# A change to a kernel

A Trainium2 kernel in raw Bass. Each change is traced through the code before it is run; then its result is given, and at the end why.

## The inputs

From the reference program:

~~~python
D_MODEL = 1024
BATCH = 1
SEQ = 256
DEPTH = 2
CONV_CH = 512
CONV_K = 3
GLA_HEADS = 4
GLA_DK = 64
GLA_DV = 128
GLA_KW = GLA_HEADS * GLA_DK
GLA_VW = GLA_HEADS * GLA_DV
GLA_RANK = 16
GLA_TAU = 16.0
GLA_CHUNK = 64
N_BRANCH = 2
IN_SIZES = (CONV_CH, CONV_CH, CONV_CH, GLA_KW, GLA_KW, GLA_VW, GLA_VW, GLA_RANK, D_MODEL, D_MODEL)
IN_COLS = 3 * CONV_CH + 2 * GLA_KW + 2 * GLA_VW + GLA_RANK + 2 * D_MODEL
D_FF = 2816
N_EXPERTS = 8
TOP_K = 2
D_FF_EXPERT = 3584
N_DENSE = (DEPTH + 1) // 2
N_MOE = DEPTH // 2
EPS = 1e-6
kernel_name = "hybrid_conv_gla_moe_block"
_drawn_inputs = setup_inputs
def setup_inputs(seed: int = 0) -> dict:
    key = jax.random.key(seed)
    ks = jax.random.split(key, 24)
    f32 = jnp.float32
    def nrm(k, shape, fan_in):
        return jax.random.normal(k, shape, f32) * (fan_in ** -0.5)
    def gain(k, shape):
        return 1.0 + 0.02 * jax.random.normal(k, shape, f32)
    return {
        "x": jax.random.normal(ks[0], (BATCH, SEQ, D_MODEL), f32),
        "ln1_g": gain(ks[1], (DEPTH, D_MODEL)),
        "w_in": nrm(ks[2], (DEPTH, D_MODEL, IN_COLS), D_MODEL),
        "w_a2": nrm(ks[3], (DEPTH, GLA_RANK, GLA_KW), GLA_RANK),
        "b_a": 0.1 * jax.random.normal(ks[4], (DEPTH, GLA_KW), f32),
        "conv_w": nrm(ks[5], (DEPTH, CONV_K, CONV_CH), CONV_K),
        "gla_norm_g": gain(ks[6], (DEPTH, GLA_DV)),
        "w_branch": nrm(ks[7], (DEPTH, N_BRANCH, CONV_CH, D_MODEL), CONV_CH),
        "w_out": nrm(ks[8], (DEPTH, D_MODEL, D_MODEL), D_MODEL),
        "ln2_g": gain(ks[9], (DEPTH, D_MODEL)),
        "ffn_w_gate": nrm(ks[10], (N_DENSE, D_MODEL, D_FF), D_MODEL),
        "ffn_w_up": nrm(ks[11], (N_DENSE, D_MODEL, D_FF), D_MODEL),
        "ffn_w_down": nrm(ks[12], (N_DENSE, D_FF, D_MODEL), D_FF),
        "w_router": nrm(ks[13], (N_MOE, D_MODEL, N_EXPERTS), D_MODEL),
        "moe_w_gate": nrm(ks[14], (N_MOE, N_EXPERTS, D_MODEL, D_FF_EXPERT), D_MODEL),
        "moe_w_up": nrm(ks[15], (N_MOE, N_EXPERTS, D_MODEL, D_FF_EXPERT), D_MODEL),
        "moe_w_down": nrm(ks[16], (N_MOE, N_EXPERTS, D_FF_EXPERT, D_MODEL), D_FF_EXPERT),
        "final_g": gain(ks[17], (D_MODEL,)),
    }
def setup_inputs(seed=0):
    import zlib
    import numpy as np
    out = dict(_drawn_inputs(seed))
    spreads = {}
    factors = {}
    for name, (base, spread) in spreads.items():
        noise = np.random.default_rng([zlib.crc32(name.encode()), seed]).standard_normal(out[name].shape)
        drawn = base * np.exp(spread * noise) if base else spread * noise
        out[name] = __import__('jax').numpy.asarray(drawn.astype(out[name].dtype))
    for name, factor in factors.items():
        out[name] = (out[name] * factor).astype(out[name].dtype)
    return out
~~~

## The kernel

This version passes the check below. Parts that the changes do not touch are left out, as marked.

~~~python
from contextlib import ExitStack
import numpy as np
import concourse.bass as bass
from concourse import mybir
F32 = mybir.dt.float32
F32R = mybir.dt.float32r
I32 = mybir.dt.int32
F16 = mybir.dt.float16
ALU = mybir.AluOpType
ACT = mybir.ActivationFunctionType
AX = mybir.AxisListType
P = 128
D = 1024
SEQ = 256
TB = SEQ // P
KT = D // P
# ... lines 17 to 22 left out
DV = 128
# ... lines 24 to 28 left out
L = 64
NCH = SEQ // L
FF = 2816
# ... lines 32 to 40 left out
H = 6
# ... lines 42 to 55 left out
UNIT_NAMES = (["alow"] + [w[0] for w in WIN[2:]] + [f"ya{n}" for n in range(4)] + [f"yb{n}" for n in range(4)]
              + [f"wo{n}" for n in range(4)])
UNIT = {name: n for n, name in enumerate(UNIT_NAMES)}
UNIT_BANK = {"v0": 4, "v1": 5, **{name: n % 4 for n, name in enumerate(UNIT_NAMES)}}
# ... lines 60 to 62 left out
STEPS = FF // 256
# ... lines 64 to 97 left out
K_ID, K_PW = 0, 128
# ... lines 99 to 125 left out
def trunk(nc, x_d, ln1_d, w_in_d, w_al_d, w_a2_d, small_d, gla_g_d, w_br_d, w_out_d, ln2_d, fg_d, fu_d, fd_d,
          w_r_d, eg_d, eu_d, ed_d, fin_d, const_d, out_d):
    with ExitStack() as ctx:
        def sb(name, shape, dt=F32):
            return ctx.enter_context(nc.sbuf_tensor(name, shape, dt))
        def sem(name):
            return ctx.enter_context(nc.semaphore(name))
        bank = [ctx.enter_context(nc.psum_tensor(f"bank{n}", [P, 512], F32)) for n in range(8)]
# ... lines 134 to 144 left out
        xt_hi = sb("xt_hi", [P, KT, SEQ], F32R)
        xt_lo = sb("xt_lo", [P, KT, SEQ], F32R)
# ... lines 147 to 149 left out
        fh_hi, fh_lo = (area[:, n * 1024:(n + 1) * 1024].rearrange("p (s k t) -> p s k t", s=2, k=2) for n in (0, 1))
# ... lines 151 to 186 left out
        al_raw = carve(3072, DEPTH, KT, RANK)
        one_row = carve(3072 + DEPTH * KT * RANK, P)[0:1, :]
        al = carve(10248, SEQ)
        KEPT = WORK - 4096
        assert KEPT >= max(R * CHUNK, 12808)
        hn = carve(KEPT, TB, D)
        gate = carve(KEPT, 2, KT, SEQ)
        sg = carve(KEPT + 2048, 512)
        hf = carve(KEPT + 2560, 2, 512)
        rt = carve(KEPT + 3584, 512)
        lt = hf[0:NE, 0, 0:SEQ]
        ex = carve(WORK_SLOTS * CHUNK, GROUPS, KT, 32)
# ... lines 199 to 226 left out
        ident = const[:, K_ID:K_ID + P]
        ones = const[:, K_ONE:K_ONE + P]
        params_in = sem("params_in")
        base_in, mix_in = sem("base_in"), sem("mix_in")
        x_in = [sem("x_in0"), sem("x_in1")]
        gain_in, gain_spread = sem("gain_in"), sem("gain_spread")
        al_in, al_hi, al_lo, al_full = (sem(n) for n in ("al_in", "al_hi", "al_lo", "al_full"))
        raw_in = [sem(f"raw_in{n}") for n in range(R)]
        moe_in = [sem(f"moe_in{n}") for n in range(RING)]
        half_used = sem("half_used")
        hi_done, lo_done, piece_used = sem("hi_done"), sem("lo_done"), sem("piece_used")
        turned = sem("turned")
        y_full = sem("y_full")
        x_new = sem("x_new")
        sq_done, hn_done = sem("sq_done"), sem("hn_done")
        sq_half, ms_done, rs_done, oms_done, ors_done = (
            sem(n) for n in ("sq_half", "ms_done", "rs_done", "oms_done", "ors_done"))
        th_done, tl_done = sem("th_done"), sem("tl_done")
        dve_step, act_step, pool_step = sem("dve_step"), sem("act_step"), sem("pool_step")
        al_done, z_full, z_read, abs_done, log_done, b_done = (sem(n) for n in (
            "al_done", "z_full", "z_read", "abs_done", "log_done", "b_done"))
        q_done, k_done, v_done, xc_done, silu_done, gate_done, gs_done = (sem(n) for n in (
            "q_done", "k_done", "v_done", "xc_done", "silu_done", "gate_done", "gs_done"))
        eb_done, expo_done, exp_done, qk_done, kd_made, qi_done = (sem(n) for n in (
            "eb_done", "expo_done", "exp_done", "qk_done", "kd_made", "qi_done"))
        kdt_full, kdt_done, inc_full, st_done, sc_full, sc_done, o_full, o_sq, yb_done = (sem(n) for n in (
            "kdt_full", "kdt_done", "inc_full", "st_done", "sc_full", "sc_done", "o_full", "o_sq", "yb_done"))
        o_part = sem("o_part")
# ... lines 255 to 260 stand in the diff
                             "rank_full", "routed", "init_done"))
        rank_read, lt_done = sem("rank_read"), sem("lt_done")
        perm_done, gather_full, ex_done, pt_done = (sem(n) for n in (
            "perm_done", "gather_full", "ex_done", "pt_done"))
        keys_turned, keys_copied = sem("keys_turned"), sem("keys_copied")
        hn_out, keys_out, keys_in, rows_sum, rows_done, fetch_in = (sem(n) for n in (
            "hn_out", "keys_out", "keys_in", "rows_sum", "rows_done", "fetch_in"))
        esg_done, ehf_done, eh_done = (sem(n) for n in ("esg_done", "ehf_done", "eh_done"))
        ey_h, ey_l, scat_full, scat_done = (sem(n) for n in (
            "ey_h", "ey_l", "scat_full", "scat_done"))
        stored = sem("stored")
        def turns(ap, parts=2):
# ... lines 273 to 278 stand in the diff
            return ap.rearrange("p m (b a) -> p m b a", b=2)
        def later(ap, size):
            return ap.rearrange("p (n s m) -> p n s m", s=2, m=size)[:, :, 1, :]
        def unit_read(l, name):
            kind, n = (name, 0) if name in ("alow", "q", "k") else (name[:2], int(name[2:]))
            if name in ("alow", "q", "k"):
                return {"alow": al_done, "q": q_done, "k": k_done}[name], l + 1
            if kind in ("xc", "gc", "gb", "go"):
                return {"xc": xc_done, "gc": gc_done, "gb": ya_made, "go": silu_done}[kind], 2 * l + n + 1
            if kind in ("ga", "gr"):
                return gate_done, 8 * l + 4 * (kind == "gr") + n + 1
            return {"ya": pa_done, "yb": pb_done}[kind], 4 * l + n + 1
        NORM_TURNED = [N_TURNED * (n // 2) + 6 * (n % 2) for n in range(4)]
        block = ctx.enter_context(nc.Block())
        @block.sync
        def _(sp):
            def load(c, src, wait=None):
                if wait is not None:
                    sp.wait_ge(lo_done, wait)
                elif c >= R:
                    sp.wait_ge(lo_done, 2 * (c - R) + 2)
# ... lines 300 to 309 left out
            load(0, rows(w_in_d[0], 0, KT, WIN[0][1], 256))
            sp.dma_start(x[:, 1, :], x_d[0, P:2 * P, :]).then_inc(x_in[1], 16)
            load(1, rows(w_in_d[0], 0, KT, WIN[1][1], 256))
            for l in range(DEPTH):
                c = MIX_BASE[l] // 2
                for n, (_, col) in enumerate(WIN):
                    if l == 0 and n < 2:
                        continue
                    load(c + n, rows(w_in_d[l], 0, KT, col, 256))
# ... lines 319 to 328 left out
                if l == 0:
                    c = FFN_BASE // 2
                    load(c, rows(fg_d[0], 0, KT, 0, 256))
                    load(c + 1, rows(fu_d[0], 0, KT, 0, 256))
                    with sp.Fori(0, (STEPS - 1) // 2) as r:
# ... lines 334 to 342 left out
                    load(c + 3 * STEPS - 1, rows(fd_d[0], 2 * (STEPS - 1), 2, 0, D))
                    load_gain(2, ln1_d[1])
            def load_item(i, e, free):
                def put(n, size, src):
                    free(n)
# ... lines 348 to 353 left out
                for s in range(ESTEPS):
                    for w, first in ((eg_d, G_AT[s]), (eu_d, U_AT[s])):
                        for k in range(KT):
# ... lines 357 to 361 left out
            def free_main(i, n):
# ... lines 363 to 365 left out
                elif m < RING:
                    sp.wait_ge(lo_done, 2 * (MOE_BASE // 2 - R + m - WORK_SLOTS) + 2)
# ... lines 368 to 382 left out
            for n in range(2 * TB):
                t, cols = n // 2, slice(512 * (n % 2), 512 * (n % 2) + 512)
                sp.wait_ge(hn_done, 4 * 4 + n + 1)
                sp.dma_start(out_d[0, t * P:(t + 1) * P, cols], hn[:, t, cols]).then_inc(stored, 16)
            sp.wait_ge(stored, 16 * 2 * TB)
        @block.scalar
        def _(act):
# ... lines 390 to 395 left out
            def split(q, turn=None, used=None):
                c = q // 2
                if q % 2 == 0:
                    act.wait_ge(raw_in[c % R], 16 * (c // R + 1) if turn is None else turn)
                if used is not None:
                    act.wait_ge(piece_used, used)
                elif q >= H:
                    act.wait_ge(piece_used, q - H + 1)
                src = raw(c % R, q % 2 * PIECE, PIECE)
                nc.scalar.copy(w_hi[:, q % H, :], src).then_inc(hi_done, 1)
            def until(q):
                while cur[0] < min(q, MOE_BASE):
                    n = cur[0]
                    split(n)
                    cur[0] += 1
            def full(l, name):
                act.wait_ge(piece_used, MIX_BASE[l] + UNIT_PIECES[name])
                return bank[UNIT_BANK[name]]
            def norm_squares(n, parts, done=0):
                for p in parts:
# ... lines 416 to 421 left out
                    cols = slice(512 * (p % 2), 512 * (p % 2) + 512)
# ... lines 423 to 430 left out
            for l in range(DEPTH):
# ... lines 432 to 434 left out
                if l == 0:
                    norm_squares(0, (0, 1))
                    until(1)
                    norm_transposed(0, (0,))
                    until(2)
                    norm_transposed(0, (1,))
                    until(3)
                    norm_squares(0, (2, 3))
                    until(4)
                    act.wait_ge(al_in, 16)
                    nc.scalar.copy(al_both[:, :, :, 0:RANK], al_raw).then_inc(al_hi, 1)
                    norm_transposed(0, (2, 3))
                    until(H)
                else:
                    norm_squares(2, range(4))
                    norm_transposed(2, (0, 1))
                    until(base + H)
                    norm_transposed(2, (2, 3))
                def value(n, l=l):
                    src = full(l, f"v{n}")
                    nc.scalar.copy(halves(v[:, :, 256 * n:256 * n + 256]), unturned(src[:, :], TB)).then_inc(v_done, 1)
# ... lines 456 to 466 left out
                nc.scalar.mul(halves(qT[:, :, :]), unturned(src[:, :], HP), DK ** -0.5).then_inc(q_done, 1)
                after(3)
                src = full(l, "k")
                nc.scalar.copy(halves(kT[:, :, :]), unturned(src[:, :], HP)).then_inc(k_done, 1)
                for n in range(2):
                    after(4 + n)
                    src = full(l, f"xc{n}")
                    nc.scalar.copy(halves(cv[:, 2 * n:2 * n + 2, :]), unturned(src[:, :], 2)).then_inc(xc_done, 1)
# ... lines 475 to 480 left out
                nc.scalar.copy(ya_hi[:, :, :], cv[:, :, :]).then_inc(ya_h, 1)
                for n in range(2):
                    after(10 + n)
                    src = full(l, f"go{n}")
                    nc.scalar.activation(halves(gs[:, :, 256 * n:256 * n + 256]), unturned(src[:, :], TB), ACT.Silu
                                         ).then_inc(silu_done, 1)
                for n in range(8):
                    after(12 + n)
                    if n == 1:
                        act.wait_ge(kdt_full, l + 1)
                        nc.scalar.copy(kd[:, :, :, :], bank[7][:, :].rearrange("p (b h n) -> p b h n", b=TB, h=HP)
# ... lines 492 to 494 left out
                    nc.scalar.activation(halves(gate[:, n // 4, 2 * (n % 4):2 * (n % 4) + 2, :]),
                                         unturned(src[:, :], 2), ACT.Sigmoid).then_inc(gate_done, 1)
# ... lines 497 to 503 left out
                for n in range(2):
                    act.wait_ge(turned, N_TURNED * l + 4 + n + 1)
                    nc.scalar.copy(yb_hi[:, 2 * n:2 * n + 2, :],
                                   bank[4 + n][:, :].rearrange("p (b t) -> p b t", b=2)).then_inc(yt_h, 1)
                for n in range(2):
                    after(22 + n)
                    for m in range(2):
                        act.wait_ge(mg_made, 4 * l + 2 * n + m + 1)
                        kk = 4 * n + 2 * m
                        nc.scalar.copy(xt_hi[:, kk:kk + 2, :], gate[:, 1, kk:kk + 2, :]).then_inc(mg_h, 1)
                until(base + MIX_PIECES + H - 4)
                norm_squares(2 * l + 1, (0, 1))
                until(base + MIX_PIECES + H - 3)
                norm_squares(2 * l + 1, (2,))
                norm_transposed(2 * l + 1, (0,))
                norm_squares(2 * l + 1, (3,))
                norm_transposed(2 * l + 1, (1, 2, 3))
                until(base + MIX_PIECES + H)
                if l == 0:
# ... lines 523 to 534 stand in the diff
                            def loop_split(lo, hi, first=first):
                                for n in range(lo, hi):
                                    q = first + H + n
                                    split(q, turn=16 * r + 16 * (q // 2 // R + 1), used=12 * r + q - H + 1)
                            loop_split(0, 2)
                            act.wait_ge(piece_used, 12 * r + first + 2)
                            nc.scalar.activation(sg[:, :], bank[0][:, :], ACT.Silu).then_inc(sg_done, 1)
                            loop_split(2, 4)
                            act.wait_ge(hf_done, 2 * r + s + 2)
                            nc.scalar.copy(fh_hi[:, 1 - s, :, :],
                                           hf[:, 1 - s, :].rearrange("p (k t) -> p k t", k=2)).then_inc(fh_h, 1)
                            loop_split(4, 6)
                    cur[0] = q0 + 4 + 6 * (STEPS - 1) + H
                    until(q0 + FFN_PIECES + H - 2)
            act.wait_ge(dif_done, 1)
            nc.scalar.activation(rt[:, 64:66], rt[:, 66:68], ACT.Exp).then_inc(pex_done, 1)
            def output_split(used):
                act.wait_ge(half_used, used)
                nc.scalar.copy(ys_hi[:, 0:512], bank[6][:, :]).then_inc(ey_h, 1)
                nc.scalar.copy(ys_hi[:, 512:768], bank[7][:, 0:256]).then_inc(ey_h, 1)
            act.wait_ge(routed, 1)
            n_items = act.value_load(items[0:1, 0:1], min_val=NE, max_val=MAX_ITEMS)
            with act.Fori(0, n_items) as i:
                def gate_silu(s):
                    act.wait_ge(half_used, ITEM * i + G_AT[s] + KT + 1)
                    if s:
                        act.wait_ge(eh_done, ESTEPS * i + s)
                    for g in range(GROUPS):
                        nc.scalar.activation(by_row(msg[:, g, :]), by_pair(bank[g]), ACT.Silu).then_inc(esg_done, 1)
# ... lines 564 to 569 left out
        def _(dve):
# ... lines 571 to 576 left out
            def split(q, done=None):
                dve.wait_ge(hi_done, q + 1 if done is None else done)
                src = raw(q // 2 % R, q % 2 * PIECE, PIECE)
                nc.vector.tensor_tensor(w_lo[:, q % H, :], src, w_hi[:, q % H, :].bitcast(F32),
                                        ALU.subtract).then_inc(lo_done, 1)
            def until(q):
                while cur[0] < min(q, MOE_BASE):
                    n = cur[0]
                    split(n)
                    cur[0] += 1
            def full(l, name):
                dve.wait_ge(piece_used, MIX_BASE[l] + UNIT_PIECES[name])
                return bank[UNIT_BANK[name]]
            def first_square(n, t):
                dve.wait_ge(sq_done, 4 * n + 2 * t + 1)
                nc.vector.tensor_scalar(ms[:, t:t + 1], ss[:, 2 * t:2 * t + 1], 1.0 / D, EPS, ALU.mult, ALU.add
                                        ).then_inc(sq_half, 1)
            def mean_square(n, t):
                dve.wait_ge(sq_half, 2 * n + t + 1)
                dve.wait_ge(sq_done, 4 * n + 2 * t + 2)
                nc.vector.scalar_tensor_tensor(out=ms[:, t:t + 1], in0=ss[:, 2 * t + 1:2 * t + 2], scalar=1.0 / D,
                                               in1=ms[:, t:t + 1], op0=ALU.mult, op1=ALU.add).then_inc(ms_done, 1)
            def scaled(n, p):
                t, cols = p // 2, slice(512 * (p % 2), 512 * (p % 2) + 512)
# ... lines 601 to 606 left out
                else:
                    if p == 0:
                        dve.wait_ge(gain_in, 16 * (n + 1))
                    g = gain[:, cols]
                if n == 3:
                    for q in (2 * (p % 2), 2 * (p % 2) + 1):
                        def quarter(ap, q=q):
                            return ap.rearrange("p (j q r) -> p j q r", q=QUARTERS, r=32)[:, :, q, :]
                        ins = nc.vector.scalar_tensor_tensor(
                            out=hn[:, t, q * QW:(q + 1) * QW].rearrange("p (j r) -> p j r", r=32),
                            in0=quarter(x[:, t, :]), scalar=rs[:, t:t + 1], in1=quarter(gain[:, :]),
                            op0=ALU.mult, op1=ALU.mult)
                    ins.then_inc(hn_done, 1)
                    return
                nc.vector.scalar_tensor_tensor(out=hn[:, t, cols], in0=x[:, t, cols], scalar=rs[:, t:t + 1],
                                               in1=g, op0=ALU.mult, op1=ALU.mult
                                               ).then_inc(hn_done, 1)
            def turned_low(n, m):
                dve.wait_ge(th_done, 4 * n + m + 1)
                kk, own_t = 4 * (m % 2), slice(m // 2 * P, (m // 2 + 1) * P)
                nc.vector.tensor_tensor(xt_lo[:, kk:kk + 4, own_t],
                                        bank[4 * (n % 2) + m][:, :].rearrange("p (k t) -> p k t", k=4),
                                        xt_hi[:, kk:kk + 4, own_t].bitcast(F32), ALU.subtract
                                        ).then_inc(tl_done, 1)
            def residual_add(p, src, n):
                t, cols = p // 2, slice(512 * (p % 2), 512 * (p % 2) + 512)
                own_x = x[:, t, cols].rearrange("p (b a) -> p b a", b=2)
                nc.vector.tensor_tensor(own_x, own_x, unturned(src[:, :])[:, 0, :, :], ALU.add).then_inc(x_new, 1)
# ... lines 635 to 639 left out
            for l in range(DEPTH):
# ... lines 641 to 645 left out
                if l == 0:
# ... lines 647 to 661 left out
                    nc.vector.tensor_tensor(al_both[:, :, :, RANK:2 * RANK], al_raw, al_both[:, :, :, 0:RANK].bitcast(F32),
                                            ALU.subtract).then_inc(al_lo, 1)
# ... lines 664 to 666 left out
                else:
                    def add_ffn(p):
                        if p < 3:
                            dve.wait_ge(y_full, 1 + (1, 1, 2)[p])
                        else:
                            dve.wait_ge(piece_used, FFN_BASE + FFN_PIECES)
# ... lines 673 to 691 left out
                nc.vector.tensor_copy(al[0:2 * RANK, :].rearrange("p (b a) -> p b a", b=2),
                                      unturned(bank[UNIT_BANK["alow"]][0:2 * RANK, 0:SEQ])[:, 0, :, :]).then_inc(al_done, 1)
# ... lines 694 to 701 left out
                nc.vector.scalar_tensor_tensor(out=la[:, :, :], in0=zz[:, :, :], scalar=-1.0, in1=zz[:, :, :],
                                               op0=ALU.mult, op1=ALU.max).then_inc(abs_done, 1)
# ... lines 704 to 714 left out
                for n in range(2):
# ... lines 716 to 718 left out
                    nc.vector.tensor_tensor(halves(u[:, 2 * n:2 * n + 2, 2:SEQ + 2]), unturned(src[:, :], 2),
                                            halves(cv[:, 2 * n:2 * n + 2, :]), ALU.mult).then_inc(gc_done, 1)
# ... lines 721 to 730 left out
                def scores(batch):
# ... lines 732 to 750 left out
                    dve.sem_inc(sc_done, 1)
                for n in range(2):
# ... lines 753 to 755 left out
                    nc.vector.tensor_tensor(turned_cv, unturned(src[:, :], 2), turned_cv, ALU.mult).then_inc(ya_made, 1)
# ... lines 757 to 775 left out
                dve.sem_inc(st_done, 1)
# ... lines 777 to 780 left out
                for t in range(TB):
                    dve.wait_ge(o_sq, TB * l + t + 1)
                    nc.vector.tensor_scalar(oss[:, t, :], oss[:, t, :], 1.0 / DV, EPS, ALU.mult, ALU.add
# ... lines 784 to 787 left out
                    for h in range(HEADS):
                        cols = slice(h * DV, (h + 1) * DV)
                        ins = nc.vector.scalar_tensor_tensor(out=yb[:, t, cols], in0=bank[6 + t][:, cols],
                                                             scalar=ors[:, t, h:h + 1], in1=gs[:, t, cols],
                                                             op0=ALU.mult, op1=ALU.mult)
                    ins.then_inc(yb_done, 1)
                def branch_a(n):
                    for m in range(2):
# ... lines 796 to 799 left out
                        half_gate = halves(gate[:, 0, kk:kk + 2, :])
                        nc.vector.tensor_tensor(half_gate, half_gate, unturned(src[:, :], 2), ALU.mult).then_inc(pa_done, 1)
                after(20)
                branch_a(0)
                for n in range(2):
                    dve.wait_ge(yt_h, 2 * l + n + 1)
                    nc.vector.tensor_tensor(yb_lo[:, 2 * n:2 * n + 2, :],
                                            bank[4 + n][:, :].rearrange("p (b t) -> p b t", b=2),
                                            yb_hi[:, 2 * n:2 * n + 2, :].bitcast(F32), ALU.subtract).then_inc(yt_l, 1)
                after(21)
                branch_a(1)
                for n in range(2):
                    for m in range(2):
# ... lines 813 to 815 left out
                        half_gate = halves(gate[:, 1, kk:kk + 2, :])
                        nc.vector.tensor_tensor(half_gate, half_gate, unturned(src[:, :], 2), ALU.mult).then_inc(pb_done, 1)
                    until(base + 2 * (22 + n) + 1 + H)
# ... lines 819 to 825 left out
                    until(base + 2 * (22 + n) + 2 + H)
                    for m in range(2):
                        kk = 4 * n + 2 * m
                        dve.wait_ge(mg_h, 4 * l + 2 * n + m + 1)
                        nc.vector.tensor_tensor(xt_lo[:, kk:kk + 2, :], gate[:, 1, kk:kk + 2, :],
                                                xt_hi[:, kk:kk + 2, :].bitcast(F32), ALU.subtract).then_inc(mg_l, 1)
                until(base + MIX_PIECES + H - 4)
                def add_mixer(p, l=l):
                    t, half = p // 2, p % 2
                    if t == 0:
                        dve.wait_ge(y_full, 3 * l + 1)
                    else:
                        dve.wait_ge(piece_used, MIX_BASE[l] + MIX_PIECES - 2 + 2 * half)
                    residual_add(p, bank[UNIT_BANK[f"wo{2 * half + t}"]], 2 * l + 1)
# ... lines 840 to 847 left out
                until(base + MIX_PIECES + H - 3)
# ... lines 849 to 852 left out
                turned_low(n, 1)
                scaled(n, 2)
                scaled(n, 3)
                turned_low(n, 2)
                turned_low(n, 3)
                if l == 0:
                    until(base + MIX_PIECES + H)
                    def hidden(count, s, used):
                        dve.wait_ge(sg_done, count)
                        dve.wait_ge(piece_used, used)
                        nc.vector.tensor_tensor(hf[:, s, :], sg[:, :], bank[1][:, :], ALU.mult).then_inc(hf_done, 1)
                        dve.wait_ge(fh_h, count)
                        nc.vector.tensor_tensor(fh_lo[:, s, :, :], hf[:, s, :].rearrange("p (k t) -> p k t", k=2),
                                                fh_hi[:, s, :, :].bitcast(F32), ALU.subtract).then_inc(fh_l, 1)
                    dve.wait_ge(wr_h, 1)
# ... lines 868 to 875 stand in the diff
                            for n in range(4):
                                split(q + n, done=12 * r + q + n + 1)
                            hidden(2 * r + s + 2, 1 - s, 12 * r + q0 + 8 + 6 * s)
                            for n in range(4, 6):
                                split(q + n, done=12 * r + q + n + 1)
                    cur[0] = q0 + 4 + 6 * (STEPS - 1) + H
                    until(q0 + FFN_PIECES + H - 2)
            def r2(at):
                return rt[:, at:at + TB]
            def r8(at):
                return rt[:, at:at + TB * NE].rearrange("p (b e) -> p b e", b=TB)
            lg, one1, one2, tmp = r8(0), r8(16), r8(32), r8(48)
            m1, m2, k1, pex, dif, p1, p2 = r2(68), r2(70), r2(72), r2(64), r2(66), r2(74), r2(76)
            mask, over, run, cnt = r8(80), rt[:, 96:112], rt[:, 112:128], rt[:, 128:136]
            sel = rt[:, 136:136 + EXTRA * LV * NE].rearrange("p (n e) -> p n e", n=EXTRA)
# ... lines 891 to 895 left out
            nc.vector.tensor_copy(lt.rearrange("p (b a) -> p b a", b=2), unturned(bank[0][0:NE, 0:SEQ])[:, 0, :, :]
# ... lines 897 to 899 left out
            def pick(logits, best, one):
                step(nc.vector.tensor_reduce(best, logits, AX.X, ALU.max))
                for t in range(TB):
                    ins = nc.vector.scalar_tensor_tensor(out=tmp[:, t, :], in0=logits[:, t, :], scalar=best[:, t:t + 1],
                                                         in1=rev, op0=ALU.is_equal, op1=ALU.mult)
# ... lines 905 to 910 left out
            step(nc.vector.scalar_tensor_tensor(out=lg, in0=one1, scalar=-3.0e38, in1=lg, op0=ALU.mult, op1=ALU.add))
            pick(lg, m2, one2)
            nc.vector.tensor_tensor(dif, m2, m1, ALU.subtract).then_inc(dif_done, 1)
# ... lines 914 to 916 left out
            nc.vector.scalar_tensor_tensor(out=keys[:, :, 0:NE],
                                           in0=bank[5][:, 0:TB * NE].rearrange("p (b e) -> p b e", b=TB),
                                           scalar=1.0, in1=mask, op0=ALU.add, op1=ALU.mult).then_inc(rank_read, 1)
# ... lines 920 to 927 left out
            step(nc.vector.tensor_tensor_scan(run, const[:, K_ONE:K_ONE + LV * NE], over, 0.0, ALU.mult, ALU.add))
            nc.vector.tensor_copy(fitems[:, 1:1 + NE], const[:, K_EID:K_EID + NE])
            nc.vector.tensor_scalar(fitems[:, 0:1], run[:, LV * NE - 1:LV * NE], float(NE), None, ALU.add)
            for n in range(EXTRA):
                ins = nc.vector.scalar_tensor_tensor(out=sel[:, n, :], in0=run, scalar=float(n + 1), in1=over,
                                                     op0=ALU.is_equal, op1=ALU.mult)
            step(ins)
            step(nc.vector.tensor_reduce(deep, sel[:, :, NE:LV * NE], AX.X, ALU.add))
            def picked(pairs):
                for n, (src, _) in enumerate(pairs):
                    ins = nc.vector.tensor_tensor(prod[:, n, :, :].rearrange("p n (v e) -> p (n v) e", e=NE),
                                                  sel.rearrange("p n (v e) -> p (n v) e", e=NE),
                                                  src.unsqueeze(1).to_broadcast([P, EXTRA * LV, NE]), ALU.mult)
# ... lines 941 to 946 left out
            for t in range(TB):
                ins = nc.vector.scalar_tensor_tensor(out=keys[:, t, NE:NE + EXTRA], in0=deep, scalar=-float(SLOTS),
                                                     in1=keys[:, t, NE:NE + EXTRA], op0=ALU.mult, op1=ALU.add)
# ... lines 950 to 976 left out
            def residual(n, count, i):
                t, half = n // 2, n % 2
                dve.wait_ge(scat_full, count + 1)
                for q in (2 * half, 2 * half + 1):
                    cols = slice(256 * q, 256 * q + 256)
# ... lines 982 to 1004 left out
            with dve.Fori(0, n_items) as i:
                def hidden(s):
                    dve.wait_ge(half_used, ITEM * i + U_AT[s] + KT + 1)
                    done = GROUPS * ESTEPS * i + GROUPS * s
                    for g in range(GROUPS):
                        dve.wait_ge(esg_done, done + g + 1)
                        h = by_row(msg[:, g, :])
                        nc.vector.tensor_tensor(h, h, by_pair(bank[3 + g]), ALU.mult).then_inc(ehf_done, 1)
                    dve.wait_ge(ehf_done, done + GROUPS)
                    nc.vector.transpose(eh[s].rearrange("p g n s -> p (g n s)"), msg.rearrange("p g n -> p (g n)")
                                        ).then_inc(eh_done, 1)
# ... lines 1016 to 1036 left out
        def _(pool):
# ... lines 1038 to 1048 left out
            for l in range(DEPTH):
# ... lines 1050 to 1061 left out
                for h in range(HP):
# ... lines 1063 to 1080 left out
                    nc.gpsimd.tensor_tensor(kdT[:, h, :], kT[:, h, :], exd[:, NL, :], ALU.mult).then_inc(kd_made, 1)
                    if h == 0:
                        pool.wait_ge(eb_done, l + 1)
                        nc.gpsimd.tensor_tensor(qiT[:, :, :], qT[:, :, :], eb[:, :, :], ALU.mult).then_inc(qi_done, 1)
# ... lines 1085 to 1125 left out
        def _(pe):
            def mm(out, lhs, rhs, first=False, last=False):
                return nc.tensor.matmul(out, lhs, rhs, start=first, stop=last, skip_group_check=True)
            def mm3(out, sta, mov, first=False, last=False):
                mm(out, sta[0], mov[0], first)
                mm(out, sta[0], mov[1])
                return mm(out, sta[1], mov[0], False, last)
            def piece(q, done=None):
                pe.wait_ge(lo_done, q + 1 if done is None else done)
                return w_hi[:, q % H, :], w_lo[:, q % H, :]
            def pair(p, f):
                return f(p[0]), f(p[1])
            def claim(l, name):
# ... lines 1139 to 1141 left out
                else:
                    pe.wait_ge(tl_done, 8 * l + n + 1)
                return bank[n % 4]
            def transposes(n, t, j):
                pe.wait_ge(hn_done, 4 * n + 2 * t + j + 1)
                for k in range(4):
                    kk = 4 * j + k
                    ins = nc.tensor.transpose(bank[4 * (n % 2) + 2 * t + j][:, k * P:(k + 1) * P],
                                              hn[:, t, kk * P:(kk + 1) * P], ident)
                ins.then_inc(turned, 1)
            def channels(out, q0, blocks=2, counts=(None, None), ready=None):
                for half in range(2):
                    w = piece(q0 + half, counts[half])
                    w = pair(w, lambda a: a.rearrange("p (k n) -> p k n", k=4))
                    for k in range(4):
                        kk = 4 * half + k
                        if ready is not None and kk % 4 == 0:
                            pe.wait_ge(tl_done, ready + 3 + kk // 4)
                        for b in range(blocks):
                            ins = mm3(out[:, b * SEQ:(b + 1) * SEQ],
                                      pair(w, lambda a: a[:, k, b * P:(b + 1) * P]),
                                      (turns(xt_hi[:, kk, :]), turns(xt_lo[:, kk, :])),
                                      kk == 0 and b == 0, kk == KT - 1 and b == blocks - 1)
                    ins.then_inc(piece_used, 1)
            def tokens(out, q0):
                for half in range(2):
# ... lines 1168 to 1174 left out
                    ins.then_inc(piece_used, 1)
            def keep_warm(count, out=bank[7]):
                for _ in range(count):
                    mm(out[:, :], zeros[:, :], zeros[:, 0:1].to_broadcast([P, 512]), True, True)
            def value_pass(q0, n, half, t, ready):
                pe.wait_ge(tl_done, ready + 2 * t + half + 1)
# ... lines 1181 to 1186 left out
                if t == TB - 1:
                    ins.then_inc(piece_used, 1)
            def low_rank(out, l):
                pe.wait_ge(al_lo, 1)
                pe.wait_ge(tl_done, 8 * l + 4)
# ... lines 1192 to 1205 left out
            for l in range(DEPTH):
# ... lines 1207 to 1240 left out
                def scores(batch):
# ... lines 1242 to 1247 left out
                    for m in range(first, min(first + 4, NL + 1)):
                        for c in range(NCH):
                            for a in range(2):
                                rows = slice(a * DK, (a + 1) * DK)
                                cols = slice(c * L, (c + 1) * L)
# ... lines 1253 to 1297 left out
                for t in range(TB):
                    for head in range(HEADS):
                        for c in range(2):
                            rows = slice(c * L, (c + 1) * L)
                            cols = slice(head * DV, (head + 1) * DV)
                            ins = mm(bank[6 + t][rows, cols], sc[rows, t, head, :], v[rows, t, cols], head == 0)
                ins.then_inc(o_part, 1)
                for a in range(2):
                    pe.wait_ge(o_part, 2 * l + a + 1)
                    krows = slice(a * DK, (a + 1) * DK)
# ... lines 1308 to 1318 left out
                def branch(q0, y, first, names, l=l):
                    outs = [claim(l, name) for name in names]
                    for half in range(2):
                        w = pair(piece(q0 + half), lambda a: a.rearrange("p (k n) -> p k n", k=2))
                        for k in range(2):
                            kk = 2 * half + k
                            if first is not None and k == 0:
                                pe.wait_ge(yt_l, first + half + 1)
                            for b in range(4):
                                ins = mm3(outs[b // 2][:, b % 2 * SEQ:(b % 2 + 1) * SEQ],
                                          pair(w, lambda a: a[:, k, b * P:(b + 1) * P]),
                                          (turns(y[0][:, kk, :]), turns(y[1][:, kk, :])), kk == 0 and b % 2 == 0,
                                          kk == CB - 1 and b % 2 == 1)
                        ins.then_inc(piece_used, 1)
# ... lines 1333 to 1335 left out
                def y_transposed(l=l):
                    for n in range(2):
                        for t in range(TB):
                            pe.wait_ge(yb_done, TB * l + t + 1)
                        for k in range(2):
                            for t in range(TB):
                                kk = 2 * n + k
                                ins = nc.tensor.transpose(bank[4 + n][:, (2 * k + t) * P:(2 * k + t + 1) * P],
                                                          yb[:, t, kk * P:(kk + 1) * P], ident)
# ... lines 1345 to 1351 left out
                def out_piece(kh, half, s, t, l=l, q=q):
                    w = pair(piece(q + 4 * kh + 2 * half + s), lambda a: a.rearrange("p (k n) -> p k n", k=2))
                    pe.wait_ge(mg_l, 4 * l + 2 * kh + s + 1)
                    for k in range(2):
                        kk = 4 * kh + 2 * s + k
                        ins = mm3(outs[2 * half + t][:, :],
                                  (xt_hi[:, kk, t * P:(t + 1) * P], xt_lo[:, kk, t * P:(t + 1) * P]),
                                  pair(w, lambda a: turns(a[:, k, :])), kk == 0, kk == KT - 1)
                    return ins
                for half in range(2):
                    for t in range(TB):
                        outs[2 * half + t] = claim(l, f"wo{2 * half + t}")
                    for s in range(2):
                        for t in range(TB):
                            ins = out_piece(0, half, s, t)
                        ins.then_inc(piece_used, 1)
                for t in range(TB):
                    for half in range(2):
                        for s in range(2):
                            if (t, half, s) == (1, 1, 1):
                                transposes(2 * l + 1, 0, 0)
                            ins = out_piece(1, half, s, t)
                            if t == TB - 1:
                                ins.then_inc(piece_used, 1)
# ... lines 1376 to 1391 stand in the diff
                    def down_part(w, s, k, t, half, last=False):
                        return mm3(bank[4 + 2 * t + half][:, :],
                                   (own(fh_hi[:, s, k, :], t), own(fh_lo[:, s, k, :], t)),
                                   pair(w, lambda a: turns(a[:, 512 * half:512 * half + 512])), False, last)
                    def down(q, s, counts, count):
                        pe.wait_ge(fh_l, count)
                        for k in range(2):
                            w = piece(q + k, done=counts[k])
                            for t in range(TB):
# ... lines 1401 to 1412 stand in the diff
                            up(q, counts, 2 * r + s + 1)
                            down(q + 4, s, counts[4:], 2 * r + s + 1)
                    pe.wait_ge(fh_l, STEPS)
                    w = [piece(q0 + FFN_PIECES - 2 + k) for k in range(2)]
                    for t in range(TB):
                        for half in range(2):
                            for k in range(2):
                                ins = down_part(w[k], 0, k, t, half, k == 1)
                                if (t, half) == (1, 1):
                                    ins.then_inc(piece_used, 1)
                            if (t, half) in ((0, 1), (1, 0)):
                                ins.then_inc(y_full, 1)
            pe.wait_ge(wr_l, 1)
            for k in range(KT):
                if k % 4 == 0:
                    pe.wait_ge(tl_done, 12 + 3 + k // 4)
                ins = mm3(bank[0][0:NE, 0:SEQ], (wr_hi[:, k, :], wr_lo[:, k, :]),
                          (turns(xt_hi[:, k, :]), turns(xt_lo[:, k, :])),
                          k == 0, k == KT - 1)
            ins.then_inc(lg_full, 1)
            pe.wait_ge(lt_done, 1)
            for t in range(TB):
                ins = nc.tensor.transpose(bank[1][:, t * NE:(t + 1) * NE], lt[:, t * P:(t + 1) * P], ident[0:NE, 0:NE])
            ins.then_inc(lg_full, 1)
            keep_warm(12)
# ... lines 1438 to 1446 left out
            def gather():
                for g in range(GROUPS):
                    cols = slice(g % 2 * 256, (g % 2 + 1) * 256)
                    for t in range(TB):
                        for q in range(4):
                            ins = mm(bank[g // 2][32 * q:32 * q + 32, cols],
# ... lines 1453 to 1456 left out
            def scatter(ys_count):
                pe.wait_ge(ey_l, ys_count)
                pe.wait_ge(pt_done, ys_count - 1)
                for t in range(TB):
                    for ys in (ys_hi, ys_lo):
                        for g in range(GROUPS):
                            at = (g * TB + t) * P
                            for q in range(4):
                                rows = slice(32 * q, 32 * q + 32)
                                ins = mm(bank[4 + q][:, 256 * t:256 * t + 256], perm_t[rows, at:at + P],
                                         ys[rows, 256 * g:256 * g + 256],
                                         t == 0 and ys is ys_hi and g == 0, ys is ys_lo and g == GROUPS - 1)
# ... lines 1469 to 1482 left out
            def wide_unit(i, first_bank, at, ks):
                for kk in ks:
                    w = landed(i, at + kk, WIDTH).rearrange("p (n q r) -> p n q r", n=DOWN, q=4)
                    for g in range(GROUPS):
                        for q in range(4):
                            ins = mm(bank[first_bank + g][32 * q:32 * q + 32, 0:BLOCKS * 32], ex[:, g, kk, :],
                                     w[:, :, q, :], kk == 0, kk == KT - 1)
                    ins.then_inc(half_used, 1)
            def expert_down(i, s):
                for n in range(DOWN):
                    w = landed(i, D_AT[s] + n, PAIR * D).rearrange("p (c d) -> p c d", c=PAIR)
                    for c in range(PAIR):
                        first = s == 0 and n == 0 and c == 0
                        last = s == ESTEPS - 1 and n == DOWN - 1 and c == PAIR - 1
                        for g in range(GROUPS):
                            cols = slice(g % 2 * 256, (g % 2 + 1) * 256)
# ... lines 1499 to 1558 left out
~~~

## The check

Each version is built for the chip and then run in the instruction-level simulator with its race detector on. The run must end, and the outputs must be finite and agree with the reference within bounds. A version can fail by a data race, a semaphore race, a deadlock, NaN or inf, wrong values, a read of memory that it has not written, or a refusal by the build. The simulator fills memory that was never written with NaN and refuses most reads of bytes that still belong to an earlier tile. The race detector takes semaphore waits and drains, with what follows from them, as order. Queue order serves between TensorE's matmuls and transposes, except in the row-tile case below; on another engine it does not order a compute instruction's write after an earlier compute instruction's read, whatever the distance. It also counts as data races, when nothing orders them, two engines on one PSUM bank and 32-partition quadrant, reads included; two matmuls from different row tiles of one tiling mode into one bank and quadrant; and two Pool instructions in which different Q7 cores both read or both write the same 16 partitions, the cores being counted from each operand's start partition. A wait on an engine's compute instruction covers its earlier compute instructions. Most reads of SBUF or PSUM bytes last written under another tensor's name are refused, padding included.

## Change 1, to the kernel above

~~~diff
--- before.py
+++ after.py
@@ -255,6 +255,8 @@
         gc_done, pa_done, pb_done = sem("gc_done"), sem("pa_done"), sem("pb_done")
         ya_made, ya_h, ya_l, yt_h, yt_l, mg_made, mg_h, mg_l = (sem(n) for n in (
             "ya_made", "ya_h", "ya_l", "yt_h", "yt_l", "mg_made", "mg_h", "mg_l"))
+        first_gate, first_up, first_sg, first_hf, first_turned = (sem(n) for n in (
+            "first_gate", "first_up", "first_sg", "first_hf", "first_turned"))
         sg_done, hf_done, fh_h, fh_l = (sem(n) for n in ("sg_done", "hf_done", "fh_h", "fh_l"))
         wr_h, wr_l, lg_full, dif_done, pex_done, mask_done, rank_full, routed, init_done = (
             sem(n) for n in ("wr_h", "wr_l", "lg_full", "dif_done", "pex_done", "mask_done",
@@ -273,6 +275,9 @@
             return ap.rearrange("p (b a) -> p a b", b=parts)
         def unturned(ap, blocks=1):
             return ap.rearrange("p (m a b) -> p m b a", m=blocks, b=2)
+        def by_block(ap):
+            return ap.rearrange("p k (a b) -> p k b a", b=TB)
+        FIRST_BANK = [(3, 1), (0, 2)]
         def own(ap, t):
             return ap.rearrange("p (a b) -> p a b", b=TB)[:, :, t]
         def halves(ap):
@@ -523,12 +528,17 @@
                     act.wait_ge(params_in, 48)
                     nc.scalar.copy(wr_hi[:, :, :], wr_raw[:, :, :]).then_inc(wr_h, 1)
                     q0 = FFN_BASE
-                    until(q0 + 2 + H)
-                    act.wait_ge(piece_used, q0 + 2)
-                    nc.scalar.activation(sg[:, :], bank[0][:, :], ACT.Silu).then_inc(sg_done, 1)
-                    until(q0 + 4 + H)
-                    act.wait_ge(hf_done, 1)
-                    nc.scalar.copy(fh_hi[:, 0, :, :], hf[:, 0, :].rearrange("p (k t) -> p k t", k=2)).then_inc(fh_h, 1)
+                    for t in range(TB):
+                        if t == 0:
+                            act.wait_ge(first_gate, 1)
+                        else:
+                            act.wait_ge(piece_used, q0 + 2)
+                        nc.scalar.activation(halves(sg[:, 256 * t:256 * t + 256].unsqueeze(1)),
+                                             unturned(bank[FIRST_BANK[t][0]][:, 0:256]), ACT.Silu).then_inc(first_sg, 1)
+                        until(q0 + 2 * t + 2 + H)
+                    act.wait_ge(first_turned, 1)
+                    nc.scalar.copy(by_block(fh_hi[:, 0, :, :]),
+                                   bank[3][:, :].rearrange("p (k t a) -> p k t a", k=2, t=TB)).then_inc(fh_h, 1)
                     with act.Fori(0, (STEPS - 1) // 2) as r:
                         for s in range(2):
                             first = q0 + 4 + 6 * s
@@ -868,8 +878,23 @@
                     nc.vector.tensor_tensor(wr_lo[:, :, :], wr_raw[:, :, :], wr_hi[:, :, :].bitcast(F32), ALU.subtract
                                             ).then_inc(wr_l, 1)
                     q0 = FFN_BASE
-                    until(q0 + 4 + H)
-                    hidden(1, 0, q0 + 4)
+                    for t in range(TB):
+                        dve.wait_ge(first_sg, t + 1)
+                        if t == 0:
+                            dve.wait_ge(first_up, 1)
+                        else:
+                            dve.wait_ge(piece_used, q0 + 4)
+                        cols = slice(256 * t, 256 * t + 256)
+                        nc.vector.tensor_tensor(halves(hf[:, 0:1, cols]), halves(sg[:, cols].unsqueeze(1)),
+                                                unturned(bank[FIRST_BANK[t][1]][:, 0:256]), ALU.mult).then_inc(first_hf, 1)
+                        until(q0 + 2 * t + 2 + H)
+                    dve.wait_ge(first_hf, TB)
+                    dve.wait_ge(fh_h, 1)
+                    nc.vector.tensor_tensor(by_block(fh_lo[:, 0, :, :]),
+                                            bank[3][:, :].rearrange("p (k t a) -> p k t a", k=2, t=TB),
+                                            by_block(fh_hi[:, 0, :, :].bitcast(F32)), ALU.subtract).then_inc(fh_l, 1)
+                    dve.sem_inc(sg_done, 1)
+                    dve.sem_inc(hf_done, 1)
                     with dve.Fori(0, (STEPS - 1) // 2) as r:
                         for s in range(2):
                             q = q0 + 4 + 6 * s + H
@@ -1376,16 +1401,35 @@
                     if t == 0:
                         ins.then_inc(y_full, 1)
                 transposes(2 * l + 1, 0, 1)
-                keep_warm(8, bank[UNIT_BANK["wo0"]])
-                transposes(2 * l + 1, 1, 0)
-                transposes(2 * l + 1, 1, 1)
-                keep_warm(4, bank[UNIT_BANK["wo0"]])
+                if l:
+                    keep_warm(8, bank[UNIT_BANK["wo0"]])
+                    transposes(2 * l + 1, 1, 0)
+                    transposes(2 * l + 1, 1, 1)
+                    keep_warm(4, bank[UNIT_BANK["wo0"]])
+                else:
+                    keep_warm(3, bank[UNIT_BANK["wo2"]])
                 if l == 0:
                     q0 = FFN_BASE
-                    def up(q, counts, free, ready=None):
+                    def first_pass(t, u):
+                        for half in range(2):
+                            pe.wait_ge(tl_done, 4 + 2 * t + half + 1)
+                            w = pair(piece(q0 + 2 * u + half), lambda a: a.rearrange("p (k n) -> p k n", k=4))
+                            for k in range(4):
+                                kk = 4 * half + k
+                                ins = mm3(bank[FIRST_BANK[t][u]][:, 0:256],
+                                          (xt_hi[:, kk, t * P:(t + 1) * P], xt_lo[:, kk, t * P:(t + 1) * P]),
+                                          pair(w, lambda a: turns(a[:, k, :])), kk == 0, kk == KT - 1)
+                            if t == TB - 1:
+                                ins.then_inc(piece_used, 1)
+                        if t == 0:
+                            ins.then_inc((first_gate, first_up)[u], 1)
+                        pe.wait_ge(lo_done, q0 + 2 * u + 2)
+                    def up(q, counts, free, between=None):
                         if free is not None:
                             pe.wait_ge(sg_done, free)
-                        channels(bank[0], q, counts=counts[0:2], ready=ready)
+                        channels(bank[0], q, counts=counts[0:2])
+                        if between is not None:
+                            between()
                         if free is not None:
                             pe.wait_ge(hf_done, free)
                         channels(bank[1], q + 2, counts=counts[2:4])
@@ -1401,12 +1445,31 @@
                                 for half in range(2):
                                     ins = down_part(w, s, k, t, half)
                             ins.then_inc(piece_used, 1)
-                    up(q0, (None,) * 4, None, ready=4)
+                    def first_hidden_turned():
+                        pe.wait_ge(first_hf, TB)
+                        for k in range(2):
+                            for t in range(TB):
+                                ins = nc.tensor.transpose(bank[3][:, (2 * k + t) * P:(2 * k + t + 1) * P],
+                                                          hf[:, 0, 256 * t + k * P:256 * t + (k + 1) * P], ident)
+                        ins.then_inc(first_turned, 1)
+                    first_pass(0, 0)
+                    transposes(1, 1, 0)
+                    transposes(1, 1, 1)
+                    first_pass(0, 1)
+                    first_pass(1, 0)
+                    first_pass(1, 1)
                     pe.wait_ge(init_done, 1)
                     pe.wait_ge(tl_done, 8)
                     for n in range(4):
                         mm(bank[4 + n][:, :], zeros[:, :], zeros[:, 0:1].to_broadcast([P, 512]), True)
-                    with pe.Fori(0, (STEPS - 1) // 2) as r:
+                    q = q0 + 4
+                    pe.wait_ge(first_sg, TB)
+                    up(q, (None,) * 4, None, first_hidden_turned)
+                    down(q + 4, 0, (None, None), 1)
+                    q = q0 + 10
+                    up(q, (None,) * 4, 2)
+                    down(q + 4, 1, (None, None), 2)
+                    with pe.Fori(1, (STEPS - 1) // 2) as r:
                         for s in range(2):
                             q = q0 + 4 + 6 * s
                             counts = [12 * r + q + n + 1 for n in range(6)]
~~~

### Trace

1. Hunks in order.
- H1: new semaphores first_gate, first_up, first_sg, first_hf, first_turned.
- H2: `by_block`; `FIRST_BANK = [(3, 1), (0, 2)]`: t=0 gate bank 3, up bank 1; t=1 gate bank 0, up bank 2.
- H3 (ACT): two Silu into sg halves from banks 3 and 0; fh_hi[:,0] copied from bank 3; the wait on hf_done 1 and the sg_done increment go.
- H4 (DVE): two products into hf[:,0] from banks 1 and 2; fh_lo[:,0] from bank 3; bare sem_inc of sg_done and hf_done; `hidden(1, 0, ...)` goes.
- H5 (PE): for l=0 `keep_warm(3, bank[wo2])`; `first_pass`; `up` loses `ready`, gains `between`.
- H6 (PE): four first passes, transposes(1,1,*) moved, hf transposed into bank 3, trip r=0 peeled, `Fori(1, 5)`.

2. Banks of the wo units. `out_piece` uses `outs[2 * half + t]`, and `claim` returns `bank[n % 4]`. WIN is left out, but the loop `for n in range(8): after(12 + n)` and `after(20)` for branch_a put ga0..gr3 at 12..19, ya at 20..23, yb 24..27, wo 28..31 in UNIT_NAMES (alow 0, q, k, xc0.. shift this: alow 0, q 1, k 2, xc 3-4, gc 5-6, gb 7-8, go 9-10, ga/gr 11-18). The two counts disagree: `after` counts chunks, where v0, v1 occupy WIN[0:2] and alow has no chunk. With `after(3)` before k and `after(4 + n)` before xc, WIN is v0, v1, q, k, xc0 (4), so WIN[2:] holds indices 2..19, 18 names. UNIT: alow 0, names 1..18, ya 19..22, yb 23..26, wo 27..30. Banks: wo0 3, wo1 0, wo2 1, wo3 2. This matches FIRST_BANK: t=0 uses wo0 and wo2 (banks 3, 1), t=1 uses wo1 and wo3 (banks 0, 2).

3. `keep_warm(3, bank 1)` and `first_pass(0, 0)` into bank 3. Are DVE's residual reads of wo0 and wo2 done? `transposes(1, 0, 0)` waits hn_done 4+0+0+1=5 and `transposes(1, 0, 1)` waits 6. scaled(1,0) needs rs[:,0], built from both squares of x[:,0], which follow add_mixer(0) (bank wo0=3) and add_mixer(1) (wo2=1). A wait on a DVE instruction covers its earlier ones, so hn_done 6 orders both writes. The call order of lines 840 to 847 is left out; the data dependence forces it.

4. Banks 0 and 2 for t=1. `first_pass(1, 0)` follows `transposes(1, 1, 1)`, waiting hn_done 4+2+1+1=8, and waits tl_done 7 and 8. scaled(1,3) comes after add_mixer(2), add_mixer(3) by the same dependence, so wo1 and wo3 are read. Transposes target bank 4+2t+j = 6, 7, unchanged.

5. xt inputs. first_pass waits tl_done 4+2t+half+1: 5, 6 for t=0, 7, 8 for t=1. `turned_low(1, m)` gives count 4+m+1, kk=4(m%2), block m//2: matches. xt_hi is covered by `th_done` inside turned_low.

6. Deadlock in the reordered norm? first_pass(0,0) needs tl_done 5, 6 and lo_done q0+1, q0+2, q0=base+MIX_PIECES. ACT: norm_transposed(1,0), squares(3), norm_transposed(1,(1,2,3)); part 1 needs only transposes(1,0,1), already issued. Pieces: ACT `until(q0 + H - 3)` splits up to q0+2, DVE the same before `turned_low(n, 1)`; lo_done reaches q0+3. first_pass(0,0) completes, the transposes then wait hn_done 7, 8, and `scaled(n, 2)`, `scaled(n, 3)` follow turned_low(1) with no PE need. first_pass(0,1) needs lo_done q0+4; ACT's `until(q0 + H)` comes after th_done 8, and splits q0+3..q0+5 need piece_used q0-2..q0, met by the out pieces; DVE's follows turned_low(3). The chain completes.

7. piece_used: only t=1 passes increment: q0+1, q0+2 (u=0), q0+3, q0+4 (u=1). Earlier t=0 matmuls on the same weights complete before, since the Trainium skill, "TensorE: Matmul & The Clock Gate", states matmuls end in program order. ACT: Silu t=0 on first_gate, `until(q0+8)` needs q0+1, q0+2; Silu t=1 waits q0+2; `until(q0+10)` needs q0+4. DVE: product t=0, `until(q0+8)`, product t=1 waits first_sg 2 and q0+4. For t=0 each `ins` gets one increment; for t=1 one. No cycle.

8. Peeled up(q0+4). `pe.wait_ge(first_sg, TB)` orders the bank 0 overwrite after Silu t=1. `between` waits first_hf 2: bank 3 was read by Silu t=0 (covered by first_sg 2), and bank 1's read by product t=0 is covered before `channels(bank[1])`. channels(bank 0) needs lo_done q0+6, made earlier. channels(bank 1) needs q0+8, made before product t=1. down needs fh_l 1 and lo_done q0+10; DVE `until(q0+10)` precedes fh_lo. All are met.

9. Bank 3 readers: ACT copy after first_turned; DVE waits fh_h 1 before reading it. No two engines at once. Its next write is in layer 1, after PE's fh_l waits.

10. ACT loop r=0, s=0: Silu writes all of sg after piece_used q0+6. Are DVE's reads of sg done? The ACT copy earlier waited first_turned, which follows first_hf 2. Ordered. Then `act.wait_ge(hf_done, 2)`.

11. The bare increments. `dve.sem_inc(sg_done, 1)` now shares sg_done with ACT. ACT's Silu (r=0, s=0) increments after piece_used q0+6 and loop_split(0,2), which needs piece_used q0+5, q0+6; nothing ties it to DVE's sem_inc, so either can come first. Which waits exist? None for 1: the peeled up passes free None. For 2: DVE `hidden(2)` and PE `up(q0+10, ..., 2)`. Could ACT alone reach 2? Its second Silu (s=1) needs piece_used q0+12, which needs the PE past its wait on sg_done 2. So 2 is always DVE's plus ACT's first. One meeting set only.

12. hf_done: both increments come from DVE in order; the bare one makes 1, `hidden(2)` makes 2. No wait for 1 remains: PE uses free 2, ACT 2r+s+2. The Trainium skill, "PSUM — Partial Sum Buffer", warns that a sequencer increment is not a completion signal; no wait rests on it alone here.

13. hf[:,0] write-after-read. PE transposes read it; DVE rewrites it in `hidden(3, 0)`, after its fh_h 1 wait, which follows first_turned. hf[:,1] is first written in hidden(2). `fh_hi[:,0]` and fh_lo alias `area`; earlier users are ordered by the final out pieces as before, first_turned lying later on PE than the old point.

14. Values. Bank columns come in `turns` order (a b); `unturned` into `halves` restores channel order in sg and hf. hf[:,0] holds [token, 256t+channel]. Transposes give bank 3 columns (k, t, a), partition = channel k·128+p. `by_block` maps fh column a·2+t, which `own(ap, t)` reads as token a of block t. Consistent with down. Shapes: [P,1,2,128] on all three operands, [P,2,2,128] for fh. Each pass starts its bank with kk==0. The four transposes do not accumulate.

15. Loop counts. Peeled piece waits default to q+1, equal to counts at r=0; down fh_l 1, 2 equal 2r+s+1. `Fori(1, 5)` starts r=1 with free 3, q counts 12+q+n+1; last r=4 free 9, 10; then fh_l 11. The added `lo_done` wait repeats one already met.

16. Legality: one PSUM input per DVE op, fp32 transposes into an fp32 bank, F32R stationary as in out_piece. Five more semaphores is small growth; no SBUF is added.

17. Forecast. No step yields a fault. The riskiest access is the two-engine increment of sg_done, closed because ACT's second Silu waits piece_used q0+12 behind `pe.wait_ge(sg_done, 2)`; next is bank 1 under keep_warm, closed by hn_done 6. A pass is expected, with a semaphore race as the residual risk.

Verdict before the run: it passes the check (chance of passing: 72 in 100).

### Result

The version passed the check. It also gave the right result on a Trainium2 chip.

## Why change 1 passed

A near version failed with a data race:

~~~text
PsumBankConflict: PSUM bank conflict (core 0): Activation READ(bank3) and the earlier PE WRITE(bank3) both use PSUM bank 3, partitions 0-31, and nothing orders them: the earlier instruction is PE instruction #1515 and engine Activation is only synchronized with PE instructions through #1503.
Prior Instruction I-4974 :  PE Matmult out=[dt.float32@bank3_set+256:[[512, 128], [1, 256]]] in=[dt.float32r@w_hi_set+4864:[[6144, 128], [1, 128], [128, 2]], dt.float32r@xt_lo_set+768:[[2048, 128], [1, 128]]] start_tensor_calc=False stop_tensor_calc=False tile_size=(128, 128) tile_position=(0, 0) 
[cut]
~~~

From that version to this one (the hunks that bear on the fault; one other is left out):

~~~diff
--- before.py
+++ after.py
@@ -278,5 +278,5 @@
         def by_block(ap):
             return ap.rearrange("p k (a b) -> p k b a", b=TB)
-        FIRST_BANK = [3, 2]
+        FIRST_BANK = [(3, 1), (0, 2)]
         def own(ap, t):
             return ap.rearrange("p (a b) -> p a b", b=TB)[:, :, t]
@@ -535,5 +535,5 @@
                             act.wait_ge(piece_used, q0 + 2)
                         nc.scalar.activation(halves(sg[:, 256 * t:256 * t + 256].unsqueeze(1)),
-                                             unturned(bank[FIRST_BANK[t]][:, 0:256]), ACT.Silu).then_inc(first_sg, 1)
+                                             unturned(bank[FIRST_BANK[t][0]][:, 0:256]), ACT.Silu).then_inc(first_sg, 1)
                         until(q0 + 2 * t + 2 + H)
                     act.wait_ge(first_turned, 1)
@@ -887,5 +887,5 @@
                         cols = slice(256 * t, 256 * t + 256)
                         nc.vector.tensor_tensor(halves(hf[:, 0:1, cols]), halves(sg[:, cols].unsqueeze(1)),
-                                                unturned(bank[FIRST_BANK[t]][:, 256:512]), ALU.mult).then_inc(first_hf, 1)
+                                                unturned(bank[FIRST_BANK[t][1]][:, 0:256]), ALU.mult).then_inc(first_hf, 1)
                         until(q0 + 2 * t + 2 + H)
                     dve.wait_ge(first_hf, TB)
@@ -1417,7 +1417,7 @@
                             for k in range(4):
                                 kk = 4 * half + k
-                                ins = mm3(bank[FIRST_BANK[t]][:, 256 * u:256 * u + 256],
+                                ins = mm3(bank[FIRST_BANK[t][u]][:, 0:256],
                                           (xt_hi[:, kk, t * P:(t + 1) * P], xt_lo[:, kk, t * P:(t + 1) * P]),
-                                          pair(w, lambda a: turns(a[:, k, :])), kk == 0 and u == 0, kk == KT - 1 and u == 1)
+                                          pair(w, lambda a: turns(a[:, k, :])), kk == 0, kk == KT - 1)
                             if t == TB - 1:
                                 ins.then_inc(piece_used, 1)
~~~

The weak point is the pair of Silu reads, which run while TensorE is still working. The t=0 Silu waits only on `act.wait_ge(first_gate, 1)`, and `first_pass(0, 1)` runs alongside it. `FIRST_BANK = [(3, 1), (0, 2)]` with `bank[FIRST_BANK[t][u]][:, 0:256]` keeps this safe. ACT reads bank 3 while PE writes bank 1, then reads bank 0 while PE writes bank 2.

The near version used `FIRST_BANK = [3, 2]` with gate and up in one bank, at columns `256 * u:256 * u + 256`. The message shows a PE write to `bank3_set+256` against an Activation read of bank 3. Its operand `xt_lo_set+768` is kk=3, t=0, and with `w_hi` it is the third matmul of `mm3`. That is the 12th matmul of the up pass (4 × 3), which matches #1515 − #1503 = 12. So #1503 is likely the last of `transposes(1, 1, 1)`, and the read is the t=0 Silu of columns 0:256, since ACT's later read of bank 3, the `fh_hi` copy, waits on `first_turned`, which lies after the up pass on PE.

The columns were disjoint, but the rule is per bank and 32-partition quadrant. The check counts it that way, and the Trainium skill, "PSUM — Partial Sum Buffer", reports that two engines on different addresses of one bank and quadrant still collide on trn2. No chip run of the near version is shown (not run).

The trace in hindsight. Step 2's first count, "wo 28..31", is corrected within the step to 27..30, banks 3, 0, 1, 2.

Steps 7 to 11 carried the forecast, and their counts hold. The trace listed the four banks but never asked whether a Silu read overlaps the next pass's PE write. That was the real risk, and it ranked sg_done first instead.

Steps 2, 3, 4, 6, 9 and 13 rested on left-out lines: WIN, the order of `add_mixer`, q0 = base + MIX_PIECES, bank 3's next writer, and earlier users of `area`. The pass settles these and the two-engine sg_done increment for the checker.

To carry over. When a change lets ScalarE or VectorE read one matmul result from PSUM while TensorE goes on to the next group, check that the next group writes a different bank or quadrant, or that the reader waits for it, or that TensorE waits for the read before it writes the bank. Disjoint columns of one bank do not separate them.
